# A change to a kernel

A Trainium2 kernel in Tile. Each change is traced through the code before it is run; then its result is given, and at the end why.

## The inputs

From the reference program:

~~~python
D_MODEL = 1024
BATCH = 1
SEQ = 1024
DEPTH = 1
CHUNK = 64
P_DIM = 256
SB_HEAD_DIM = 64
SB_WIDTH = 3 * D_MODEL // 8
SB_HEADS = SB_WIDTH // SB_HEAD_DIM
SB_QBLOCK = 128
ML_HEADS = 4
ML_WIDTH = 3 * D_MODEL // 8
ML_HEAD_DIM = ML_WIDTH // ML_HEADS
CONV_K = 4
SGU_WIDTH = D_MODEL - SB_WIDTH - ML_WIDTH
SGU_GROUPS = 4
SGU_GROUP_DIM = SGU_WIDTH // SGU_GROUPS
SGU_BLOCK = 128
IN_SPLITS = (SB_WIDTH, SB_WIDTH, SB_WIDTH, ML_WIDTH, ML_WIDTH, ML_WIDTH, ML_WIDTH, ML_HEADS, ML_HEADS, SGU_WIDTH, SGU_WIDTH)
N_IN = 3 * SB_WIDTH + 4 * ML_WIDTH + 2 * ML_HEADS + 2 * SGU_WIDTH
N_GROUPS = 4
EXPERTS_PER_GROUP = 8
N_EXPERTS = N_GROUPS * EXPERTS_PER_GROUP
TOP_K = 2
D_EXPERT = D_MODEL // 4
MOE_BLOCK = 512
EPS = 1e-6
kernel_name = "hymba_style_sb_mlstm_gmlp_hmoe_ple"
F32 = jnp.float32
~~~

The reference program's inputs, by name, type and shape:

~~~text
x: float32 [1, 1024, 1024]
p: float32 [1, 1, 1024, 256]
norm1_g: float32 [1, 1024]
w_in: float32 [1, 1024, 3208]
conv_w: float32 [1, 4, 768]
conv_b: float32 [1, 768]
igate_b: float32 [1, 4]
fgate_b: float32 [1, 4]
mnorm_g: float32 [1, 384]
sb_out_g: float32 [1, 384]
sgu_ln_g: float32 [1, 256]
sgu_ln_b: float32 [1, 256]
sgu_w: float32 [1, 4, 128, 128]
sgu_b: float32 [1, 4, 128]
sgu_out_g: float32 [1, 256]
w_out: float32 [1, 1024, 1024]
norm2_g: float32 [1, 1024]
router_gw: float32 [1, 1024, 4]
router_gb: float32 [1, 4]
router_ew: float32 [1, 1024, 32]
router_eb: float32 [1, 32]
w_gate: float32 [1, 32, 1024, 256]
w_up: float32 [1, 32, 1024, 256]
w_down: float32 [1, 32, 256, 1024]
ple_norm_g: float32 [1, 1024]
ple_gate_w: float32 [1, 1024, 1024]
ple_proj_w: float32 [1, 256, 1024]
final_g: float32 [1024]
~~~

## The kernel

This version passes the check below. Parts that the changes do not touch are left out, as marked.

~~~python
import math
from contextlib import ExitStack
import concourse.bass as bass
import concourse.tile as tile
from concourse import mybir
from concourse.bass import ds
from concourse.masks import make_identity
from concourse._compat import with_exitstack
F32 = mybir.dt.float32
F16 = mybir.dt.float16
I32 = mybir.dt.int32
AF = mybir.ActivationFunctionType
OP = mybir.AluOpType
AX = mybir.AxisListType
PSUM = bass.MemoryType.PSUM
DRAM = bass.MemoryType.DRAM
P = 128
S = 1024
D = 1024
NT = S // P
KT = D // P
EPS = 1e-6
SW = 64.0
ISW = 1.0 / SW
HA = 6
DA = 64
WA = HA * DA
HM = 4
DM = 96
WM = HM * DM
WU = 256
NG = 4
CQA, CKA, CVA = 0, 384, 768
CQB, CKB, CVB, COB = 1152, 1536, 1920, 2304
CUC = 2696
NE = 32
EPG = 8
DE = 256
CAP = 128
BIG = 1 << 20
# ... lines 41 to 46 stand in the diff
                  router_gw, router_gb, router_ew, router_eb, w_gate, w_up, w_down,
                  ple_norm_g, ple_gate_w, ple_proj_w, final_g, out, dbg=None, stop=99):
    nc = tc.nc
    dbg = dbg or {}
    def pool(c, name, bufs=1, side="left", space=None):
        kw = {"space": space} if space is not None else {"side": side, "reuse_waits": "tile"}
        return c.enter_context(tc.tile_pool(name=name, bufs=bufs, **kw))
    const = pool(ctx, "const")
    dram = pool(ctx, "dram", space=DRAM)
    ps = pool(ctx, "ps", 1, space=PSUM)
    small = pool(ctx, "small", 4)
    jk = const.tile([P, D], F16, name="jk")
    turn = {}
    def bank(which, name, dt=F32, n=512):
        i = turn.get(which, 0)
        turn[which] = i + 1
        b = which[i % len(which)]
        return ps.tile([P, n], dt, tag="b" + b, name=name)
    def tap(name, view, src):
        if name in dbg:
            nc.sync.dma_start(view(dbg[name]), src)
    def rows(src, n):
        return bass.AP(tensor=src.tensor, offset=src.offset, ap=[[0, P], [1, n]])
    def rsq(ms, n, cnt, name, tag):
        a = small.tile([P, n], F32, name=name + "a", tag=tag + "a")
        nc.vector.tensor_scalar(a, ms, 1.0 / cnt, EPS, op0=OP.mult, op1=OP.add)
# ... lines 73 to 75 left out
    def rnorm(src, n, name, tag):
        ms = small.tile([P, 1], F32, name=name, tag=tag + "m")
        nc.scalar.activation(jk[:, :n], src, AF.Square, accum_out=ms)
        return rsq(ms, 1, n, name, tag)
    def split(hi, lo, src, scale):
        nc.scalar.activation(hi, src, AF.Copy, scale=scale)
        nc.vector.scalar_tensor_tensor(lo, src, scale, hi, op0=OP.mult, op1=OP.subtract)
    def mm3(o, a, w, first, last):
        nc.tensor.matmul(o, a[0], w[0], start=first, stop=False)
        nc.tensor.matmul(o, a[0], w[1], start=False, stop=False)
        nc.tensor.matmul(o, a[1], w[0], start=False, stop=last)
# ... lines 87 to 89 left out
    ident = const.tile([P, P], F32, name="ident")
    make_identity(nc, ident)
    identh = const.tile([P, P], F16, name="identh")
    nc.vector.tensor_copy(identh, ident)
    negm = const.tile([P, P], F16, name="negm")
    nc.vector.memset(negm, 0.0)
    nc.gpsimd.affine_select(negm, negm, pattern=[[-1, P]], compare_op=OP.is_gt, fill=-60000.0,
# ... lines 97 to 101 left out
    tri = const.tile([P, P], F16, name="tri")
# ... lines 103 to 105 left out
    ones = const.tile([P, P], F16, name="ones")
    nc.vector.memset(ones, 1.0)
    one1 = const.tile([P, 1], F32, name="one1")
    nc.vector.memset(one1, 1.0)
    gy = const.tile([P, D], F32, name="gy")
    COLS = const.tile([P, NT, P], F32, name="COLS")
    gates = const.tile([P, NT, 8], F32, name="gates")
    vec = const.tile([P, 64], F32, name="vec")
    zqk = dram.tile([2 * WM, S], F32, name="zqk")
    zvb = dram.tile([S, HM * (DM + 1)], F32, name="zvb")
    zob = dram.tile([S, WM], F32, name="zob")
    zyc = dram.tile([S, WU], F32, name="zyc")
    mxd = dram.tile([HM, S], F32, name="mxd")
    dcd = dram.tile([HM, NT], F32, name="dcd")
    hn2s = dram.tile([S, 2 * D], F16, name="hn2s")
    h2s = dram.tile([S, D], F32, name="h2s")
    pps = dram.tile([S, D], F32, name="pps")
    tab = dram.tile([S * NE, 4], I32, name="tab")
    ys = dram.tile([2 * S, D], F32, name="ys")
    cL = ExitStack()
    hp = pool(cL, "hT")
    hTh = hp.tile([P, KT, S], F16, name="hTh")
# ... lines 128 to 137 stand in the diff
            for c0, cn in cols:
# ... lines 139 to 146 stand in the diff
        for k in range(KT):
            a = [w[:, k, c0:c0 + m] for w in W]
            mm3(pz[:m], a, (hTh[:, k, sl], hTl[:, k, sl]), k == 0, k == KT - 1)
        return pz
    def projN(name, W, c0, n, t):
        pz = bank("012", name)
        sl = slice(t * P, t * P + P)
        for k in range(KT):
            mm3(pz[:, :n], (hTh[:, k, sl], hTl[:, k, sl]), [w[:, k, c0:c0 + n] for w in W], k == 0, k == KT - 1)
        return pz
    with ExitStack() as cx:
        xp = pool(cx, "xp", 3, "right")
        g1 = xp.tile([P, D], F32, name="g1", bufs=1)
        vrow = xp.tile([64, P], F32, name="vrow", bufs=1)
        nc.vector.memset(vrow, 0.0)
        for t in range(NT):
            xt = xp.tile([P, D], F32, name=f"x{t}", tag="x")
            nc.sync.dma_start(xt, x[0, t * P:(t + 1) * P, :])
            if t == 0:
                nc.scalar.dma_start(g1, rows(norm1_g, D))
                WV = load_w("wv", [(CVA, WA)])
            if t == 3:
                W0 = load_w("w0", [(CQA, P), (CKA, P)])
            r = rnorm(xt, D, f"r1_{t}", "n1")
            nc.vector.scalar_tensor_tensor(xt, xt, r, g1, op0=OP.mult, op1=OP.mult)
            for k0 in (0, 4):
                pt = bank("56", f"pt{t}{k0}")
                for k in range(4):
                    nc.tensor.transpose(pt[:, k * P:(k + 1) * P], xt[:, (k0 + k) * P:(k0 + k + 1) * P], ident)
                sl = slice(t * P, t * P + P)
                split(hTh[:, k0:k0 + 4, sl], hTl[:, k0:k0 + 4, sl], pt.rearrange("p (k t) -> p k t", t=P), 1.0)
        nc.scalar.dma_start(vrow[8:16], ple_norm_g[0].rearrange("(k c) -> k c", c=P))
        nc.scalar.dma_start(vrow[16:40], conv_w[0].rearrange("j (k c) -> (j k) c", c=P))
        nc.scalar.dma_start(vrow[40:46], conv_b[0].rearrange("(k c) -> k c", c=P))
        nc.scalar.dma_start(vrow[46:50], sgu_b[0])
        for src, o, n in ((sb_out_g, 0, WA), (mnorm_g, WA, WM), (sgu_out_g, WA + WM, WU)):
            nc.gpsimd.dma_start(gy[:, o:o + n], rows(src, n))
        pv = bank("56", "pvec")
        nc.tensor.transpose(pv[:, :64], vrow, ident[:64, :64])
        nc.vector.tensor_copy(vec, pv[:, :64])
    cR = ExitStack()
# ... lines 188 to 268 stand in the diff
    nc.gpsimd.dma_start(lb, rows(sgu_ln_b, WU))
    sw = up.tile([P, NG, P], F32, name="sw")
    nc.sync.dma_start(sw, sgu_w[0].rearrange("g t s -> t g s"))
    nc.vector.memset(sw[0:64, :, 64:128], 0.0)
    swT = up.tile([P, NG, P], F32, name="swT")
    pt = bank("012", "psw")
    for g in range(NG):
        nc.tensor.transpose(pt[:, g * P:(g + 1) * P], sw[:, g, :], ident)
    nc.vector.tensor_copy(swT, pt.rearrange("p (g t) -> p g t", t=P))
    def sgu(i, u, vt):
        st = u2.tile([P, NG, 6], F32, name=f"st{i}", tag="st")
        mv = u2.tile([P, NG, 2], F32, name=f"mv{i}", tag="mv")
        for g in range(NG):
            nc.vector.bn_stats(st[:, g], vt[:, g])
            nc.vector.bn_aggr(mv[:, g], st[:, g])
        r = rsq(mv[:, :, 1], NG, 1.0, f"rs{i}", "sv")
        vn = u2.tile([P, NG, 64], F32, name=f"vn{i}", tag="vn")
        for g in range(NG):
            nc.vector.tensor_scalar(vn[:, g], vt[:, g], mv[:, g, 0:1], r[:, g:g + 1], op0=OP.subtract, op1=OP.mult)
        vf = vn.rearrange("p g d -> p (g d)")
        nc.gpsimd.tensor_tensor(vf, vf, lg, op=OP.mult)
        nc.gpsimd.tensor_tensor(vf, vf, lb, op=OP.add)
        pm = bank("012", f"pm{i}")
        for g in range(NG):
            nc.tensor.matmul(pm[:, g * 64:(g + 1) * 64], swT[:, g], vn[:, g], start=True, stop=True)
        yc = u2.tile([P, WU], F32, name=f"yc{i}", tag="yc")
        for g in range(NG):
            gs = slice(g * 64, g * 64 + 64)
            nc.vector.scalar_tensor_tensor(yc[:, gs], pm[:, gs], vec[:, 46 + g:47 + g], u[:, gs],
                                           op0=OP.add, op1=OP.mult)
        r = rnorm(yc, WU, f"ru{i}", "su")
        nc.vector.scalar_tensor_tensor(yc, yc, r, gy[:, WA + WM:], op0=OP.mult, op1=OP.mult)
        nc.sync.dma_start(zyc[i * P:(i + 1) * P, :], yc)
        tap("y", lambda d: d[i * P:(i + 1) * P, WA + WM:], yc)
    WU2 = [load_w(f"wuv{a}", [(CUC + a * WU, WU)]) for a in range(2)]
    for i0 in (0, 4):
        uv = up.tile([P, 4, 2, WU], F32, name=f"uv{i0}", tag="uv")
        for i in range(4):
            pz = bank("012", f"puv{i0 + i}")
            sl = slice((i0 + i) * P, (i0 + i + 1) * P)
            for a in range(2):
                for k in range(KT):
                    mm3(pz[:, a * WU:(a + 1) * WU], (hTh[:, k, sl], hTl[:, k, sl]), [w[:, k, :WU] for w in WU2[a]],
                        k == 0, k == KT - 1)
            nc.scalar.activation(uv[:, i].rearrange("p a n -> p (a n)"), pz, AF.Copy, scale=ISW)
        nc.scalar.activation(uv, uv, AF.Gelu_apprx_tanh)
# ... lines 315 to 354 stand in the diff
            for tp in (2, 1, 0):
                nc.vector.scalar_tensor_tensor(ca, cx_[:, tp:tp + S], cw(tp), ca, op0=OP.mult, op1=OP.add)
            sg = cx_[:, 0:S]
            nc.vector.tensor_scalar(sg, ca, -1.0, ZCLAMP, op0=OP.mult, op1=OP.min)
            nc.scalar.activation(sg, sg, AF.Exp)
            nc.scalar.activation(sg, sg, AF.Ln, bias=one1)
# ... lines 361 to 367 stand in the diff
    wol = op_.tile([P, KT, D], F16, name="wol")
    for k0 in range(0, KT, 2):
        st = op_.tile([P, 2, D], F32, name=f"wos{k0}", tag="wos")
        nc.sync.dma_start(st, w_out[0, k0 * P:(k0 + 2) * P, :].rearrange("(k q) n -> q k n", q=P))
        split(woh[:, k0:k0 + 2], wol[:, k0:k0 + 2], st, SW)
    g2 = op_.tile([P, D], F32, name="g2")
    nc.gpsimd.dma_start(g2, rows(norm2_g, D))
    wrs = op_.tile([P, KT, 36], F32, name="wrs")
    nc.sync.dma_start(wrs[:, :, 0:4], router_gw[0].rearrange("(k q) n -> q k n", q=P))
    nc.sync.dma_start(wrs[:, :, 4:36], router_ew[0].rearrange("(k q) n -> q k n", q=P))
    wr = op_.tile([P, KT, 2, 36], F16, name="wr")
    split(wr[:, :, 0], wr[:, :, 1], wrs, SW)
# ... lines 380 to 382 left out
    fill = op_.tile([P, NE * S // P // 4, 4], I32, name="fill")
# ... lines 384 to 386 left out
        nc.gpsimd.dma_start(tab.rearrange("(a q r) c -> a q r c", q=P, a=4)[a], fill)
    wi = op_.tile([P, 4], F32, name="wi")
    nc.gpsimd.iota(wi, pattern=[[-1, 4]], base=4, channel_multiplier=0, allow_small_or_imprecise_dtypes=True)
    ei = op_.tile([P, NE], F32, name="ei")
    nc.gpsimd.iota(ei, pattern=[[1, NE]], base=0, channel_multiplier=0, allow_small_or_imprecise_dtypes=True)
    vals = op_.tile([P, NT, 2, 4], I32, name="vals")
    for k in range(2):
        nc.gpsimd.iota(vals[:, :, k, 0], pattern=[[P, NT]], base=0, channel_multiplier=1)
        nc.gpsimd.iota(vals[:, :, k, 1], pattern=[[P, NT]], base=k * S, channel_multiplier=1)
    nc.gpsimd.memset(vals[:, :, :, 3:4], 0)
    vf32 = vals.bitcast(F32)
# ... lines 398 to 451 stand in the diff
        sm = lambda n, name, dt=F32: small.tile([P, n], dt, name=f"{name}{t}", tag=name)
        gm = sm(1, "gm")
        nc.vector.tensor_reduce(gm, gl, axis=AX.X, op=OP.max)
        gx = sm(4, "gx")
        nc.vector.tensor_scalar(gx, gl, gm, None, op0=OP.subtract)
        gs = sm(1, "gs")
        nc.scalar.activation(gx, gx, AF.Exp, accum_out=gs)
        eq = sm(4, "eq")
        nc.vector.scalar_tensor_tensor(eq, gl, gm, wi, op0=OP.is_equal, op1=OP.mult)
        top = sm(1, "top")
        nc.vector.tensor_reduce(top, eq, axis=AX.X, op=OP.max)
        nc.vector.tensor_scalar(eq, eq, top, -1e30, op0=OP.is_lt, op1=OP.mult)
        em = sm(NE, "em")
        nc.vector.tensor_tensor(em.rearrange("p (g e) -> p g e", e=EPG), el.rearrange("p (g e) -> p g e", e=EPG),
                                eq.unsqueeze(2).to_broadcast([P, 4, EPG]), op=OP.add)
# ... lines 467 to 475 left out
        Mh = sm(NE, "Mh", F16)
        nc.vector.tensor_tensor(Mh, M[0], M[1], op=OP.add)
        pp_ = bank("2", f"ppos{t}")[:, :NE]
        nc.tensor.matmul(pp_, tri, Mh, start=True, stop=False)
        nc.tensor.matmul(pp_, ones, Macc, start=False, stop=True)
        nc.vector.tensor_tensor(Macc, Macc, Mh, op=OP.add)
        dx = sm(1, "dx")
        nc.vector.tensor_tensor(dx, mx[:, 1:2], mx[:, 0:1], op=OP.subtract)
        nc.scalar.activation(dx, dx, AF.Exp)
        dn = sm(1, "den")
        nc.vector.scalar_tensor_tensor(dn, dx, 1.0, gs, op0=OP.add, op1=OP.mult)
        nc.vector.reciprocal(dn, dn)
        nc.vector.tensor_scalar(vf32[:, t, 0, 2:3], dn, ISW, None, op0=OP.mult)
        nc.vector.scalar_tensor_tensor(vf32[:, t, 1, 2:3], dx, ISW, dn, op0=OP.mult, op1=OP.mult)
        slot = sm(NE, "slot")
        nc.vector.scalar_tensor_tensor(slot, pp_, float(NE), ei, op0=OP.mult, op1=OP.add)
# ... lines 492 to 496 left out
        for k in range(2):
            s_ = nc.gpsimd.indirect_dma_start(
                out=tab, out_offset=bass.IndirectOffsetOnAxis(ap=si[:, k:k + 1], axis=0),
# ... lines 500 to 502 left out
            sc.append(s_)
    cM = ExitStack()
    mp = pool(cM, "mp", 1, "right")
    m2 = pool(cM, "m2", 2, "right")
    o2 = pool(cM, "o2", 2, "right")
    DC = mp.tile([DM, HM, NT], F32, name="DC")
    nc.sync.dma_start(DC, bass.AP(tensor=dcd.tensor, offset=dcd.offset, ap=[[0, DM], [1, HM * NT]]).rearrange("p (h s) -> p h s", s=NT))
    Cst = mp.tile([DM, HM, DM + 1], F32, name="Cst")
    bc = lambda a, n: a.unsqueeze(2).to_broadcast([P, HM, n])
    def mlstm(c):
        sl = slice(c * P, c * P + P)
        qk = m2.tile([DM, 2 * HM, P], F32, name=f"qk{c}", tag="qk")
        nc.sync.dma_start(qk, zqk.rearrange("(a c) s -> c a s", c=DM)[:, :, sl])
        va = m2.tile([P, HM, DM + 1], F32, name=f"va{c}", tag="va")
        nc.sync.dma_start(va.rearrange("p h d -> p (h d)"), zvb[sl, :])
        sg = m2.tile([P, WM], F32, name=f"sg{c}", tag="sg")
        nc.sync.dma_start(sg, zob[sl, :])
        WT = m2.tile([P, HM, P], F32, name=f"WT{c}", tag="WT")
        nc.sync.dma_start(WT, bass.AP(tensor=mxd.tensor, offset=mxd.offset + c * P, ap=[[0, P], [S, HM], [1, P]]))
        for h in range(HM):
            nc.vector.scalar_tensor_tensor(WT[:, h], WT[:, h], COLS[:, c, h:h + 1], wmask, op0=OP.add, op1=OP.min)
        nc.scalar.activation(WT, WT, AF.Exp)
        pS = bank("3", f"pS{c}")
# ... lines 526 to 529 left out
        pn = bank("4", f"pn{c}")
        for h in range(HM):
            nc.tensor.matmul(pn[:, h * 97:(h + 1) * 97], Pm[:, h], va[:, h], start=True, stop=True)
        nd = m2.tile([P, HM, DM + 1], F32, name=f"nd{c}", tag="nd")
        v97 = lambda a: a[:, :HM * 97].rearrange("p (h d) -> p h d", d=97)
        if c:
            pi = bank("5", f"pi{c}")
            for h in range(HM):
                nc.tensor.matmul(pi[:, h * 97:(h + 1) * 97], qk[:, h], Cst[:, h], start=True, stop=True)
            nc.vector.tensor_tensor(nd, v97(pi), bc(COLS[:, c, 64:68], DM + 1), op=OP.mult)
            nc.vector.tensor_tensor(nd, nd, v97(pn), op=OP.add)
        else:
            nc.vector.tensor_copy(nd, v97(pn))
        if c < NT - 1:
            pk = bank("7", f"pkt{c}")
            for h in range(HM):
                nc.tensor.transpose(pk[:, h * DM:(h + 1) * DM], qk[:, HM + h], ident[:DM, :DM])
            kt = m2.tile([P, HM * DM], F32, name=f"kt{c}", tag="kt")
            nc.scalar.activation(kt, pk[:, :HM * DM], AF.Copy)
            vw = m2.tile([P, HM, DM + 1], F32, name=f"vw{c}", tag="vw")
            nc.gpsimd.tensor_tensor(vw, va, bc(COLS[:, c, 32:36], DM + 1), op=OP.mult)
            pc = bank("6", f"pcs{c}")
            for h in range(HM):
                nc.tensor.matmul(pc[:DM, h * 97:(h + 1) * 97], kt[:, h * DM:(h + 1) * DM], vw[:, h], start=True, stop=True)
            if c == 0:
                nc.vector.tensor_copy(Cst, v97(pc[:DM]))
            else:
                for h in range(HM):
                    nc.vector.scalar_tensor_tensor(Cst[:, h], Cst[:, h], DC[:, h, c:c + 1], pc[:DM, h * 97:(h + 1) * 97],
                                                   op0=OP.mult, op1=OP.add)
        dn = small.tile([P, HM], F32, name=f"dn{c}", tag="dn")
        nc.vector.scalar_tensor_tensor(dn, nd[:, :, DM], -1.0, COLS[:, c, 96:100], op0=OP.mult, op1=OP.max)
        nc.vector.tensor_tensor(dn, dn, nd[:, :, DM], op=OP.max)
        rd = small.tile([P, HM], F32, name=f"rd{c}", tag="rd")
        nc.vector.reciprocal(rd, dn)
        hh = m2.tile([P, HM, DM], F32, name=f"hh{c}", tag="hh")
        nc.vector.tensor_tensor(hh, nd[:, :, 0:DM], bc(rd, DM), op=OP.mult)
        tap("hb_raw", lambda d: d[c * P:(c + 1) * P, :].rearrange("q (h d) -> q h d", d=DM), hh)
        ms = small.tile([P, HM], F32, name=f"msm{c}", tag="ms4")
        jk = m2.tile([P, HM, DM], F32, name=f"jkm{c}", tag="jkm")
        nc.gpsimd.tensor_tensor(jk, hh, hh, op=OP.mult)
        nc.vector.tensor_reduce(ms, jk, axis=AX.X, op=OP.add)
        r = rsq(ms, HM, DM, f"rm{c}", "nm")
        nc.vector.tensor_tensor(hh, hh, bc(r, DM), op=OP.mult)
# ... lines 574 to 577 left out
    def out_proj(t, yb):
        sl = slice(t * P, t * P + P)
        yc = o2.tile([P, WU], F32, name=f"ycl{t}", tag="ycl")
        nc.sync.dma_start(yc, zyc[sl, :])
        tap("y", lambda d: d[sl, WA:WA + WM], yb)
        yT = o2.tile([P, 2, KT, P], F16, name=f"yT{t}", tag="yT")
        for a, y in enumerate((ya[:, t], yb)):
            pt = bank("7", f"yt{t}{a}")
            for b in range(3):
                nc.tensor.transpose(pt[:, b * P:(b + 1) * P], y[:, b * P:(b + 1) * P], ident)
            nc.tensor.transpose(pt[:, 3 * P:], yc[:, a * P:(a + 1) * P], ident)
            split(yT[:, 0, 4 * a:4 * a + 4], yT[:, 1, 4 * a:4 * a + 4], pt.rearrange("p (k t) -> p k t", t=P), 1.0)
        xt = o2.tile([P, D], F32, name=f"xr{t}", tag="xr")
        nc.sync.dma_start(xt, x[0, sl, :])
        h2 = o2.tile([P, D], F32, name=f"h2{t}", tag="h2")
        for nh in range(2):
            ns = slice(nh * 512, nh * 512 + 512)
            po = bank("01", f"po{t}{nh}")
            for j, k in enumerate(KMAP):
                mm3(po, (yT[:, 0, j], yT[:, 1, j]), (woh[:, k, ns], wol[:, k, ns]), j == 0, j == KT - 1)
            nc.vector.scalar_tensor_tensor(h2[:, ns], po, ISW, xt[:, ns], op0=OP.mult, op1=OP.add)
        nc.sync.dma_start(h2s[sl, :], h2)
        tap("h2", lambda d: d[sl, :], h2)
        r = rnorm(h2, D, f"ro{t}", "no")
        nc.vector.scalar_tensor_tensor(xt, h2, r, g2, op0=OP.mult, op1=OP.mult)
        hl = o2.tile([P, 2, D], F16, name=f"hl{t}", tag="hl")
        nc.scalar.activation(hl[:, 0], xt, AF.Copy)
        nc.gpsimd.tensor_tensor(hl[:, 1], xt, hl[:, 0], op=OP.subtract)
        nc.sync.dma_start(hn2s[sl, :], hl.rearrange("p a n -> p (a n)"))
        hT = o2.tile([P, 2, KT, P], F16, name=f"h2T{t}", tag="h2T")
        for a in range(2):
            pt = bank("2", f"h2t{t}{a}", F16, 1024)
            for k in range(KT):
                nc.tensor.transpose(pt[:, k * P:(k + 1) * P], hl[:, a, k * P:(k + 1) * P], identh)
            (nc.vector.tensor_copy if a else nc.scalar.copy)(hT[:, a], pt.rearrange("p (k t) -> p k t", t=P))
        pr = bank("2", f"pr{t}")[:, :72].rearrange("p (a n) -> p a n", a=2)
# ... lines 614 to 618 left out
        nc.vector.tensor_reduce(ls, pr.rearrange("p a n -> p n a"), axis=AX.X, op=OP.add)
        lt = small.tile([P, 36], F32, name=f"lt{t}", tag="lt")
        nc.vector.scalar_tensor_tensor(lt, ls, ISW, rb, op0=OP.mult, op1=OP.add)
        tap("lg", lambda d: d[sl, :], lt)
        route(t, lt)
    for c in range(NT):
# ... lines 625 to 628 left out
    pcn = bank("2", "pcn")[:, :NE]
# ... lines 630 to 632 left out
    nc.vector.tensor_reduce(mxc, cnt, axis=AX.X, op=OP.max)
# ... lines 634 to 637 left out
    cM.close()
    cO.close()
    cR.close()
    ysc = []
    def expert(e, wg, wu, wd, tb, xg, wst, wx):
        tbf = tb.bitcast(F32)
        gw = [wx.tile([P, KT, 2 * DE], F16, name=f"g{a}{e}", tag=f"g{a}") for a in "hl"]
        dw = [wx.tile([P, 2, D], F16, name=f"d{a}{e}", tag=f"d{a}") for a in "hl"]
        for a, w in enumerate((wg, wu)):
            st = wst.tile([P, KT, DE], F32, name=f"gst{e}{a}", tag="wst")
            nc.sync.dma_start(st, w.rearrange("(k q) n -> q k n", q=P))
            split(gw[0][:, :, a * DE:(a + 1) * DE], gw[1][:, :, a * DE:(a + 1) * DE], st, SW)
        st = wst.tile([P, 2, D], F32, name=f"dst{e}", tag="wst")
        nc.sync.dma_start(st, wd.rearrange("(k q) n -> q k n", q=P))
        split(dw[0], dw[1], st, SW)
        nc.gpsimd.indirect_dma_start(
            out=xg.rearrange("p a k n -> p (a k n)"), out_offset=None, in_=hn2s,
            in_offset=bass.IndirectOffsetOnAxis(ap=tb[:, 0:1], axis=0),
            bounds_check=S - 1, oob_is_err=False)
        xT = wx.tile([P, 2, KT, P], F16, name=f"xT{e}", tag="xT")
        for a in range(2):
            pt = bank("01", f"xt{e}{a}", F16, 1024)
            for k in range(KT):
                nc.tensor.transpose(pt[:, k * P:(k + 1) * P], xg[:, a, k], identh)
            (nc.vector.tensor_copy if a else nc.scalar.copy)(xT[:, a], pt.rearrange("p (k t) -> p k t", t=P))
        pg = bank("23", f"pg{e}")
# ... lines 664 to 666 left out
        nc.scalar.activation(sg_, pg[:, :DE], AF.Silu, scale=ISW)
        hm = wx.tile([P, DE], F32, name=f"hm{e}", tag="hm")
        nc.vector.scalar_tensor_tensor(hm, pg[:, DE:], ISW, sg_, op0=OP.mult, op1=OP.mult)
        ph = bank("4", f"ph{e}")
        for k in range(2):
            nc.tensor.transpose(ph[:, k * P:(k + 1) * P], hm[:, k * P:(k + 1) * P], ident)
        hT = wx.tile([P, 2, 2, P], F16, name=f"hT{e}", tag="hT")
        split(hT[:, 0], hT[:, 1], ph[:, :2 * P].rearrange("p (k t) -> p k t", t=P), 1.0)
        yo = wx.tile([P, D], F32, name=f"yo{e}", tag="yo")
        for nh in range(2):
            ns = slice(nh * 512, nh * 512 + 512)
            pd = bank("56", f"pd{e}{nh}")
            for k in range(2):
                mm3(pd, (hT[:, 0, k], hT[:, 1, k]), (dw[0][:, k, ns], dw[1][:, k, ns]), k == 0, k == 1)
            nc.scalar.activation(yo[:, ns], pd, AF.Copy, scale=tbf[:, 2:3])
        s_ = nc.gpsimd.indirect_dma_start(
            out=ys, out_offset=bass.IndirectOffsetOnAxis(ap=tb[:, 1:2], axis=0),
            in_=yo, in_offset=None, bounds_check=2 * S - 1, oob_is_err=False)
        for o in ysc if e != "o" else ():
            tc.declare_no_dep(s_.ins, o.ins, reason="distinct rows")
        ysc.append(s_)
    cP = ExitStack()
    c4 = ExitStack()
    wst = pool(c4, "wst", NWST)
    with ExitStack() as cp:
        pj = pool(cp, "pj", 2, "right")
        pw = [pj.tile([P, 2, D], F16, name=f"pj{a}", bufs=1) for a in "hl"]
        st = wst.tile([P, 2, D], F32, name="pjs", tag="wst")
        nc.sync.dma_start(st, ple_proj_w[0].rearrange("(k q) n -> q k n", q=P))
        split(pw[0], pw[1], st, SW)
        for t in range(NT):
            sl = slice(t * P, t * P + P)
# ... lines 699 to 728 left out
    for k0 in range(0, KT, 2):
        st = wst.tile([P, 2, D], F32, name=f"pgs{k0}", tag="wst")
# ... lines 731 to 752 left out
    for t in range(NT):
        sl = slice(t * P, t * P + P)
# ... lines 755 to 758 left out
        pq = g5.tile([P, D], F32, name=f"pq{t}", tag="pq")
# ... lines 760 to 767 left out
        for k0 in range(0, KT, 4):
            pt = bank("01", f"h3t{t}{k0}")
# ... lines 770 to 780 left out
        nc.gpsimd.tensor_tensor(gt, gt, pq, op=OP.mult)
# ... lines 782 to 792 left out
def kernel(**inputs):
# ... lines 794 to 800 left out
    for name in _INS:
        a = _np.ascontiguousarray(inputs[name])
        arrays[f"in_{name}_dram"] = a
        args.append(nc.dram_tensor(f"in_{name}_dram", a.shape, _mybir.dt.from_np(a.dtype), kind="ExternalInput").ap())
    for i, (shape, dtype) in enumerate(_OUTS):
        dt = _mybir.dt.from_np(_np.dtype(dtype))
        args.append(nc.dram_tensor(f"out_{i}_dram", shape, dt, kind="ExternalOutput").ap())
# ... lines 808 to 812 left out
~~~

## The check

Each version is built for the chip and then run in the instruction-level simulator with its race detector on. The run must end, and the outputs must be finite and agree with the reference within bounds. A version can fail by a data race, a semaphore race, a deadlock, NaN or inf, wrong values, a read of memory that it has not written, or a refusal by the build. The simulator fills memory that was never written with NaN and refuses most reads of bytes that still belong to an earlier tile. Tile gives a tile its slot at its first write; tiles of one tag take their slots in the order in which the code first writes them, while other ready work may be reordered; a deadlock over slots is found when the kernel is built.

## Change 1, to the kernel above

~~~diff
--- before.py
+++ after.py
@@ -41,6 +41,7 @@
 ZCLAMP = 40.0
 NB = WM + 8
 NWST = 6
+FOUR = {mybir.EngineType.PE, mybir.EngineType.Activation, mybir.EngineType.DVE, mybir.EngineType.Pool}
 @with_exitstack
 def hybrid_kernel(ctx, tc, x, p, norm1_g, w_in, conv_w, conv_b, igate_b, fgate_b, mnorm_g, sb_out_g,
                   sgu_ln_g, sgu_ln_b, sgu_w, sgu_b, sgu_out_g, w_out, norm2_g,
@@ -128,10 +129,11 @@
     hTl = hp.tile([P, KT, S], F16, name="hTl")
     wp = pool(cL, "wp", 2)
     ev = pool(cL, "ev", 2)
-    def load_w(name, cols):
+    def load_w(name, cols, defer=False):
         n = sum(c[1] for c in cols)
         wh = wp.tile([P, KT, NB], F16, name=name + "h", tag="wh")
         wl = wp.tile([P, KT, NB], F16, name=name + "l", tag="wl")
+        parts = []
         for k0 in range(0, KT, 4):
             st = wp.tile([P, 4, NB], F32, name=f"{name}s{k0}", tag="wst")
             o = 0
@@ -139,8 +141,10 @@
                 nc.sync.dma_start(st[:, :, o:o + cn],
                                   w_in[0, k0 * P:(k0 + 4) * P, c0:c0 + cn].rearrange("(k q) n -> q k n", q=P))
                 o += cn
-            split(wh[:, k0:k0 + 4, :n], wl[:, k0:k0 + 4, :n], st[:, :, :n], SW)
-        return wh, wl
+            parts.append((wh[:, k0:k0 + 4, :n], wl[:, k0:k0 + 4, :n], st[:, :, :n], SW))
+            if not defer:
+                split(*parts.pop())
+        return (wh, wl, parts) if defer else (wh, wl)
     def projT(name, W, c0, m, half):
         pz = bank("012", name)
         sl = slice(half * 512, half * 512 + 512)
@@ -188,81 +192,94 @@
     yap = pool(cR, "yap", 1, "right")
     ya = yap.tile([P, NT, WA], F32, name="ya")
     cA = ExitStack()
-    qkp = pool(cA, "qkp", 2, "right")
     vp = pool(cA, "vp", 1, "right")
     V = vp.tile([P, NT, HA, 2, DA], F16, name="V")
-    at = pool(cA, "at", 2, "right")
-    def proj_qk(j, W):
-        QH = qkp.tile([P, 2, S], F16, name=f"QH{j}", tag="QH")
-        QL = qkp.tile([P, 2, S], F16, name=f"QL{j}", tag="QL")
-        KS = qkp.tile([P, 2, S], F16, name=f"KS{j}", tag="KS")
+    def late(pend, fn):
+        for f in pend:
+            f()
+        pend[:] = [fn] if fn else []
+    def proj_qk(j, W, QK, pend):
+        QH, QL, KS = QK
         A, B = slice(0, 64), slice(64, 128)
-        for half in range(2):
-            sl = slice(half * 512, half * 512 + 512)
-            pq = projT(f"pq{j}{half}", W, 0, P, half)
+        def q_out(pq, sl):
             for q, R in ((0, A), (1, B)):
                 split(QH[R, q, sl], QL[R, q, sl], pq[R], ISW)
-            pk = projT(f"pk{j}{half}", W, P, P, half)
+            for T in (QH, QL):
+                nc.sync.dma_start(T[B, 0, sl], T[A, 0, sl])
+                nc.sync.dma_start(T[A, 1, sl], T[B, 1, sl])
+        def k_out(pk, sl):
             for q, R, O in ((0, A, B), (1, B, A)):
                 nc.scalar.activation(KS[R, q, sl], pk[R], AF.Copy, scale=ISW)
                 nc.vector.scalar_tensor_tensor(KS[O, q, sl], pk[R], ISW, KS[R, q, sl],
                                                op0=OP.mult, op1=OP.subtract)
-            for T in (QH, QL):
-                nc.sync.dma_start(T[B, 0, sl], T[A, 0, sl])
-                nc.sync.dma_start(T[A, 1, sl], T[B, 1, sl])
-        return QH, QL, KS
-    def attention(j, T):
-        QH, QL, KS = T
-        for q in range(2):
-            h = 2 * j + q
-            for i in range(NT):
-                n = (i + 1) * P
-                tsl = slice(i * P, i * P + P)
-                zc = at.tile([P, S], F32, name=f"zc{h}{i}", tag="zc")
-                sp = at.tile([P, S], F32, name=f"sp{h}{i}", tag="sp")
-                cc = at.tile([P, S], F32, name=f"cc{h}{i}", tag="cc")
-                for s0 in range(0, n, 512):
-                    m = min(512, n - s0)
-                    pz = bank("34", f"z{h}{i}{s0}")
-                    nc.tensor.matmul(pz[:, :m], QH[:, q, tsl], KS[:, q, s0:s0 + m], start=True, stop=False)
-                    last = s0 + m == n
-                    nc.tensor.matmul(pz[:, :m], QL[:, q, tsl], KS[:, q, s0:s0 + m], start=False, stop=not last)
-                    if last:
-                        nc.tensor.matmul(pz[:, m - P:m], identh, negm, start=False, stop=True)
-                    nc.vector.tensor_scalar(zc[:, s0:s0 + m], pz[:, :m], 0.125, ZCLAMP, op0=OP.mult, op1=OP.min)
-                nc.scalar.activation(sp[:, :n], zc[:, :n], AF.Exp)
-                nc.scalar.activation(sp[:, :n], sp[:, :n], AF.Ln, bias=one1)
-                nc.vector.tensor_tensor_scan(cc[:, :n][:, ::-1], one1.to_broadcast([P, n]), sp[:, :n][:, ::-1],
-                                             0.0, op0=OP.mult, op1=OP.add)
-                nc.gpsimd.tensor_tensor(zc[:, :n], zc[:, :n], cc[:, :n], op=OP.subtract)
-                nc.scalar.activation(cc[:, :n], zc[:, :n], AF.Exp)
-                pa = bank("7", f"av{h}{i}")[:, :P].rearrange("p (l d) -> p l d", l=2)
-                for s0 in range(0, i + 1, 4):
-                    m = min(4, i + 1 - s0)
-                    pt = bank("56", f"at{h}{i}{s0}")
-                    for b in range(m):
-                        nc.tensor.transpose(pt[:, b * P:(b + 1) * P], cc[:, (s0 + b) * P:(s0 + b + 1) * P], ident)
-                    ah = at.tile([P, 512], F16, name=f"ah{h}{i}{s0}", tag="ah")
-                    al = at.tile([P, 512], F16, name=f"al{h}{i}{s0}", tag="al")
-                    split(ah[:, :m * P], al[:, :m * P], pt[:, :m * P], 1.0)
-                    for b in range(m):
-                        sb = s0 + b
-                        nc.tensor.matmul(pa.rearrange("p l d -> p (l d)"), ah[:, b * P:(b + 1) * P],
-                                         V[:, sb, h].rearrange("p l d -> p (l d)"), start=(sb == 0), stop=False)
-                        nc.tensor.matmul(pa[:, 0, :], al[:, b * P:(b + 1) * P], V[:, sb, h, 0, :],
-                                         start=False, stop=(sb == i))
-                nc.vector.tensor_reduce(ya[:, i, h * DA:(h + 1) * DA], pa.rearrange("p l d -> p d l"),
-                                        axis=AX.X, op=OP.add)
+        for half in range(2):
+            sl = slice(half * 512, half * 512 + 512)
+            for i, f in ((0, q_out), (1, k_out)):
+                pz = projT(f"pq{j}{half}{i}", W, i * P, P, half)
+                late(pend, lambda f=f, pz=pz, sl=sl: f(pz, sl))
+                yield
+    def qk_tiles(j):
+        return [qkp.tile([P, 2, S], F16, name=f"{n}{j}", tag=n) for n in ("QH", "QL", "KS")]
+    class Step:
+        def __init__(self, QK, h, i):
+            self.QK, self.h, self.i, self.n = QK, h, i, (i + 1) * P
+        def scores(self):
+            QH, QL, KS = self.QK
+            h, i, n, q = self.h, self.i, self.n, self.h % 2
+            self.zc = at.tile([P, S], F32, name=f"zc{h}{i}", tag="zc", bufs=3)
+            self.sp = at.tile([P, S], F32, name=f"sp{h}{i}", tag="sp")
+            tsl = slice(i * P, i * P + P)
+            for s0 in range(0, n, 512):
+                m = min(512, n - s0)
+                pz = bank("34", f"z{h}{i}{s0}")
+                nc.tensor.matmul(pz[:, :m], QH[:, q, tsl], KS[:, q, s0:s0 + m], start=True, stop=False)
+                last = s0 + m == n
+                nc.tensor.matmul(pz[:, :m], QL[:, q, tsl], KS[:, q, s0:s0 + m], start=False, stop=not last)
+                if last:
+                    nc.tensor.matmul(pz[:, m - P:m], identh, negm, start=False, stop=True)
+                nc.vector.tensor_scalar(self.zc[:, s0:s0 + m], pz[:, :m], 0.125, ZCLAMP, op0=OP.mult, op1=OP.min)
+            nc.scalar.activation(self.sp[:, :n], self.zc[:, :n], AF.Exp)
+            nc.scalar.activation(self.sp[:, :n], self.sp[:, :n], AF.Ln, bias=one1)
+        def sums(self):
+            n, zc = self.n, self.zc
+            cc = at.tile([P, S], F32, name=f"cc{self.h}{self.i}", tag="cc")
+            nc.vector.tensor_tensor_scan(cc[:, :n][:, ::-1], one1.to_broadcast([P, n]), self.sp[:, :n][:, ::-1],
+                                         0.0, op0=OP.mult, op1=OP.add)
+            nc.gpsimd.tensor_tensor(zc[:, :n], zc[:, :n], cc[:, :n], op=OP.subtract)
+        def weights(self):
+            nc.scalar.activation(self.zc[:, :self.n], self.zc[:, :self.n], AF.Exp)
+        def turned(self):
+            h, i = self.h, self.i
+            self.a = []
+            for s0 in range(0, i + 1, 4):
+                m = min(4, i + 1 - s0)
+                pt = bank("56", f"at{h}{i}{s0}")
+                for b in range(m):
+                    nc.tensor.transpose(pt[:, b * P:(b + 1) * P], self.zc[:, (s0 + b) * P:(s0 + b + 1) * P], ident)
+                ah = at.tile([P, 512], F16, name=f"ah{h}{i}{s0}", tag="ah", bufs=4)
+                al = at.tile([P, 512], F16, name=f"al{h}{i}{s0}", tag="al", bufs=4)
+                split(ah[:, :m * P], al[:, :m * P], pt[:, :m * P], 1.0)
+                self.a += [(ah[:, b * P:(b + 1) * P], al[:, b * P:(b + 1) * P]) for b in range(m)]
+        def values(self):
+            h, i = self.h, self.i
+            pa = bank("7", f"av{h}{i}")[:, :P].rearrange("p (l d) -> p l d", l=2)
+            for sb, (ah, al) in enumerate(self.a):
+                nc.tensor.matmul(pa.rearrange("p l d -> p (l d)"), ah, V[:, sb, h].rearrange("p l d -> p (l d)"),
+                                 start=(sb == 0), stop=False)
+                nc.tensor.matmul(pa[:, 0, :], al, V[:, sb, h, 0, :], start=False, stop=(sb == i))
+            nc.vector.tensor_reduce(ya[:, i, h * DA:(h + 1) * DA], pa.rearrange("p l d -> p d l"),
+                                    axis=AX.X, op=OP.add)
+            if h == HA - 1:
+                r = rnorm(ya[:, i], WA, f"ra{i}", "na")
+                nc.vector.scalar_tensor_tensor(ya[:, i], ya[:, i], r, gy[:, 0:WA], op0=OP.mult, op1=OP.mult)
+                tap("y", lambda d: d[i * P:(i + 1) * P, 0:WA], ya[:, i])
     for t in range(NT):
         pz = projN(f"pv{t}", WV, 0, WA, t)
         src = pz[:, :WA].rearrange("p (h d) -> p h d", d=DA)
         split(V[:, t, :, 0, :], V[:, t, :, 1, :], src, ISW)
-    attention(0, proj_qk(0, W0))
-    for j in (1, 2):
-        W = load_w(f"w{j}", [(CQA + j * P, P), (CKA + j * P, P)])
-        attention(j, proj_qk(j, W))
-    up = pool(cA, "up", 1, "right")
-    u2 = pool(cA, "u2", 2, "right")
+    cU = ExitStack()
+    up = pool(cU, "up", 1, "right")
+    u2 = pool(cU, "u2", 2, "right")
     lg = up.tile([P, WU], F32, name="lng")
     nc.gpsimd.dma_start(lg, rows(sgu_ln_g, WU))
     lb = up.tile([P, WU], F32, name="lnb")
@@ -315,40 +332,36 @@
         tc.keep_in_program_order(nc.scalar.preload_act_table_set("natural_log_exp_and_others"))
         for i in range(4):
             sgu(i0 + i, uv[:, i, 0], uv[:, i, 1].rearrange("p (g d) -> p g d", g=NG))
-    cA.close()
-    for i in range(NT):
-        r = rnorm(ya[:, i], WA, f"ra{i}", "na")
-        nc.vector.scalar_tensor_tensor(ya[:, i], ya[:, i], r, gy[:, 0:WA], op0=OP.mult, op1=OP.mult)
-        tap("y", lambda d: d[i * P:(i + 1) * P, 0:WA], ya[:, i])
-    def proj_tok(nm, c0, n):
-        W = load_w("w" + nm, [(c0, n)])
+    cU.close()
+    qkp = pool(cA, "qkp", 2, "right")
+    at = pool(cA, "at", 2, "right")
+    gr = pool(cA, "gr", 1, "right")
+    def proj_ob(W, pend):
+        def ob_out(pz, t):
+            zr = ev.tile([P, HM * (DM + 1)], F32, name=f"zob{t}", tag="zr")[:, :WM]
+            nc.vector.tensor_scalar(gates[:, t, :], pz[:, WM:WM + 8], ISW, None, op0=OP.mult)
+            nc.vector.tensor_scalar(zr, pz[:, :WM], -ISW, ZCLAMP, op0=OP.mult, op1=OP.min)
+            nc.scalar.activation(zr, zr, AF.Exp)
+            nc.scalar.activation(zr, zr, AF.Ln, bias=one1)
+            nc.scalar.activation(zr, zr, AF.Exp, scale=-1.0)
+            nc.gpsimd.tensor_tensor(zr, zr, gy[:, WA:WA + WM], op=OP.mult)
+            nc.sync.dma_start(zob[t * P:(t + 1) * P, :], zr)
         for t in range(NT):
-            pz = projN(f"p{nm}{t}", W, 0, n, t)
-            zr = ev.tile([P, HM, DM + 1], F32, name=f"z{nm}{t}", tag="zr")
-            tsl = slice(t * P, t * P + P)
-            if nm == "vb":
-                nc.vector.memset(zr[:, :, DM:], 1.0)
-                nc.scalar.activation(zr[:, :, :DM], pz[:, :WM].rearrange("p (h d) -> p h d", h=HM), AF.Copy, scale=ISW)
-                nc.sync.dma_start(zvb[tsl, :], zr.rearrange("p h d -> p (h d)"))
-            else:
-                zf = zr.rearrange("p h d -> p (h d)")[:, :WM]
-                nc.vector.tensor_scalar(gates[:, t, :], pz[:, WM:WM + 8], ISW, None, op0=OP.mult)
-                nc.vector.tensor_scalar(zf, pz[:, :WM], -ISW, ZCLAMP, op0=OP.mult, op1=OP.min)
-                nc.scalar.activation(zf, zf, AF.Exp)
-                nc.scalar.activation(zf, zf, AF.Ln, bias=one1)
-                nc.scalar.activation(zf, zf, AF.Exp, scale=-1.0)
-                nc.gpsimd.tensor_tensor(zf, zf, gy[:, WA:WA + WM], op=OP.mult)
-                nc.sync.dma_start(zob[tsl, :], zf)
-    proj_tok("ob", COB, WM + 8)
-    for b, c0 in ((0, CQB), (1, CKB)):
-        W = load_w(f"wc{b}", [(c0, WM)])
-        for j in range(3):
-            jj = 3 * b + j
-            cx_ = ev.tile([P, S + 3], F32, name=f"cx{jj}", tag="cx", bufs=1)
-            nc.vector.memset(cx_[:, 0:3], 0.0)
-            for half in range(2):
-                pz = projT(f"pc{jj}{half}", W, j * P, P, half)
-                nc.scalar.activation(cx_[:, 3 + half * 512:3 + half * 512 + 512], pz, AF.Copy, scale=ISW)
+            pz = projN(f"pob{t}", W, 0, WM + 8, t)
+            late(pend, lambda pz=pz, t=t: ob_out(pz, t))
+            yield
+    def proj_vb(W, pend):
+        def vb_out(pz, t):
+            zr = ev.tile([P, HM, DM + 1], F32, name=f"zvb{t}", tag="zr")
+            nc.vector.memset(zr[:, :, DM:], 1.0)
+            nc.scalar.activation(zr[:, :, :DM], pz[:, :WM].rearrange("p (h d) -> p h d", h=HM), AF.Copy, scale=ISW)
+            nc.sync.dma_start(zvb[t * P:(t + 1) * P, :], zr.rearrange("p h d -> p (h d)"))
+        for t in range(NT):
+            pz = projN(f"pvb{t}", W, 0, WM, t)
+            late(pend, lambda pz=pz, t=t: vb_out(pz, t))
+            yield
+    def proj_conv(b, W, pend):
+        def conv(jj, cx_):
             ca = ev.tile([P, S], F32, name=f"ca{jj}", tag="ca")
             cw = lambda tp: vec[:, 16 + 6 * tp + jj:17 + 6 * tp + jj]
             nc.vector.tensor_scalar(ca, cx_[:, 3:], cw(3), vec[:, 40 + jj:41 + jj], op0=OP.mult, op1=OP.add)
@@ -361,7 +374,142 @@
             nc.scalar.activation(sg, sg, AF.Exp, scale=-1.0)
             nc.gpsimd.tensor_tensor(ca, ca, sg, op=OP.mult)
             nc.sync.dma_start(zqk[jj * P:(jj + 1) * P, :], ca)
-    proj_tok("vb", CVB, WM)
+        def cx_out(pz, half, jj, cx_):
+            nc.scalar.activation(cx_[:, 3 + half * 512:3 + half * 512 + 512], pz, AF.Copy, scale=ISW)
+            if half:
+                conv(jj, cx_)
+        for j in range(3):
+            jj = 3 * b + j
+            cx_ = ev.tile([P, S + 3], F32, name=f"cx{jj}", tag="cx", bufs=1)
+            nc.vector.memset(cx_[:, 0:3], 0.0)
+            for half in range(2):
+                pz = projT(f"pc{jj}{half}", W, j * P, P, half)
+                late(pend, lambda pz=pz, half=half, jj=jj, cx_=cx_: cx_out(pz, half, jj, cx_))
+                yield
+    def gate_rows():
+        gb = gr.tile([HM, 2], F32, name="gb")
+        nc.sync.dma_start(gb[:, 0:1], igate_b.rearrange("o h -> h o"))
+        nc.sync.dma_start(gb[:, 1:2], fgate_b.rearrange("o h -> h o"))
+        ROWS = gr.tile([P, NT, P], F32, name="ROWS")
+        nc.gpsimd.memset(ROWS, 0.0)
+        g3 = ROWS[0:4]
+        li = g3.rearrange("p c l -> p (c l)")
+        lf = gr.tile([HM, S], F32, name="lf")
+        for q, dst in ((0, li), (1, lf)):
+            for half in range(2):
+                pt = bank("56", f"g{q}{half}")
+                for t4 in range(4):
+                    nc.tensor.transpose(pt[:HM, t4 * P:(t4 + 1) * P],
+                                        gates[:, half * 4 + t4, q * HM:(q + 1) * HM], ident)
+                nc.vector.tensor_scalar(dst[:, half * 512:half * 512 + 512], pt[:HM], gb[:, q:q + 1], None, op0=OP.add)
+                yield
+        ga = gr.tile([HM, S], F32, name="ga")
+        nc.scalar.activation(ga, lf, AF.Abs)
+        nc.scalar.activation(ga, ga, AF.Exp, scale=-1.0)
+        nc.scalar.activation(ga, ga, AF.Ln, bias=one1[:HM])
+        yield
+        nc.vector.scalar_tensor_tensor(lf, lf, 0.0, ga, op0=OP.min, op1=OP.subtract)
+        yield
+        mm = gr.tile([HM, 1 + S], F32, name="mmr")
+        nc.vector.memset(mm[:, 0:1], 0.0)
+        nc.vector.tensor_tensor_scan(mm[:, 1:], lf, li, 0.0, op0=OP.add, op1=OP.max)
+        yield
+        for c in range(NT):
+            sl = slice(c * P, c * P + P)
+            nc.vector.tensor_tensor_scan(ga[:, sl], one1[:HM].to_broadcast([HM, P]), lf[:, sl], 0.0, op0=OP.mult, op1=OP.add)
+        yield
+        r3 = lambda a: a.rearrange("p (c l) -> p c l", l=P)
+        nc.vector.tensor_tensor(g3, g3, r3(ga), op=OP.subtract)
+        yield
+        nmx = r3(lf)
+        nc.vector.tensor_tensor(nmx, r3(ga), r3(mm[:, 1:]), op=OP.subtract)
+        nc.sync.dma_start(mxd, nmx.rearrange("p c l -> p (c l)"))
+        yield
+        ti = r3(ga)
+        nc.vector.tensor_tensor(ti, g3, nmx[:, :, P - 1:P].to_broadcast([HM, NT, P]), op=OP.add)
+        yield
+        nc.scalar.activation(ROWS[32:36], ti, AF.Exp)
+        yield
+        nc.vector.tensor_tensor(ti, nmx, r3(mm[:, 0:S])[:, :, 0:1].to_broadcast([HM, NT, P]), op=OP.add)
+        yield
+        nc.scalar.activation(ti, ti, AF.Exp)
+        yield
+        nc.vector.tensor_copy(ROWS[64:68], ti)
+        nc.sync.dma_start(dcd, ti[:, :, P - 1])
+        yield
+        lsc = gr.tile([HM, 1], F32, name="lsc")
+        nc.vector.memset(lsc, 0.5 * math.log(DM))
+        nc.scalar.activation(ROWS[96:100], r3(mm[:, 1:]), AF.Exp, scale=-1.0, bias=lsc)
+        for c in range(NT):
+            pt = bank("56", f"rc{c}")
+            nc.tensor.transpose(pt[:, :P], ROWS[:, c, :], ident)
+            nc.vector.tensor_copy(COLS[:, c, :], pt[:, :P])
+            if c % 2:
+                yield
+    QKS = [qk_tiles(0)]
+    pend = []
+    for _ in proj_qk(0, W0, QKS[0], pend):
+        pass
+    late(pend, None)
+    def filler():
+        jobs = [("w1", [(CQA + P, P), (CKA + P, P)], lambda W: proj_qk(1, W, QKS[1], pend)),
+                ("w2", [(CQA + 2 * P, P), (CKA + 2 * P, P)], lambda W: proj_qk(2, W, QKS[2], pend)),
+                ("wob", [(COB, WM + 8)], lambda W: proj_ob(W, pend)),
+                ("wc0", [(CQB, WM)], lambda W: proj_conv(0, W, pend)),
+                ("wc1", [(CKB, WM)], lambda W: proj_conv(1, W, pend)),
+                ("wvb", [(CVB, WM)], lambda W: proj_vb(W, pend))]
+        W = load_w(jobs[0][0], jobs[0][1], True)
+        for p_ in W[2]:
+            split(*p_)
+        side = None
+        for n, (_, _, job) in enumerate(jobs):
+            if n < 2:
+                QKS.append(qk_tiles(n + 1))
+            nxt = None
+            for g, _ in enumerate(job(W[:2])):
+                if g == 0 and n + 1 < len(jobs):
+                    nxt = load_w(jobs[n + 1][0], jobs[n + 1][1], True)
+                if g in (2, 3) and nxt:
+                    split(*nxt[2][g - 2])
+                if side:
+                    next(side, None)
+                yield
+            if n == 2:
+                late(pend, None)
+                side = gate_rows()
+            W = nxt
+        late(pend, None)
+        if side:
+            for _ in side:
+                pass
+        yield
+    with tc.manual_schedule(engines=FOUR):
+        fill_ = filler()
+        NG_ = 2 * 4 + 8 + 12 + 8
+        weight = [1.0 + 0.6 * i for i in range(NT)] * HA
+        done, acc, total = 0, 0.0, sum(weight)
+        steps = []
+        for s_i in range(HA * NT + 3):
+            if s_i >= 2 and s_i - 2 < HA * NT:
+                steps[s_i - 2].weights()
+            if s_i < HA * NT:
+                h = s_i // NT
+                steps.append(Step(QKS[h // 2], h, s_i % NT))
+                steps[s_i].scores()
+            if s_i >= 1 and s_i - 1 < HA * NT:
+                steps[s_i - 1].sums()
+            if s_i >= 2 and s_i - 2 < HA * NT:
+                steps[s_i - 2].turned()
+            if s_i >= 3:
+                steps[s_i - 3].values()
+            if s_i < HA * NT:
+                acc += weight[s_i]
+                while done < NG_ * acc / total:
+                    next(fill_, None)
+                    done += 1
+        for _ in fill_:
+            pass
+    cA.close()
     cO = ExitStack()
     op_ = pool(cO, "op", 1, "right")
     woh = op_.tile([P, KT, D], F16, name="woh")
@@ -398,54 +546,6 @@
     Macc = op_.tile([P, NE], F16, name="Macc")
     nc.vector.memset(Macc, 0.0)
     sc = []
-    with ExitStack() as cg:
-        gr = pool(cg, "gr", 1, "right")
-        gb = gr.tile([HM, 2], F32, name="gb")
-        nc.sync.dma_start(gb[:, 0:1], igate_b.rearrange("o h -> h o"))
-        nc.sync.dma_start(gb[:, 1:2], fgate_b.rearrange("o h -> h o"))
-        li = gr.tile([HM, S], F32, name="li")
-        lf = gr.tile([HM, S], F32, name="lf")
-        for q, dst in ((0, li), (1, lf)):
-            for half in range(2):
-                pt = bank("56", f"g{q}{half}")
-                for t4 in range(4):
-                    nc.tensor.transpose(pt[:HM, t4 * P:(t4 + 1) * P],
-                                        gates[:, half * 4 + t4, q * HM:(q + 1) * HM], ident)
-                nc.vector.tensor_scalar(dst[:, half * 512:half * 512 + 512], pt[:HM], gb[:, q:q + 1], None, op0=OP.add)
-        ga = gr.tile([HM, S], F32, name="ga")
-        nc.scalar.activation(ga, lf, AF.Abs)
-        nc.scalar.activation(ga, ga, AF.Exp, scale=-1.0)
-        nc.scalar.activation(ga, ga, AF.Ln, bias=one1[:HM])
-        nc.vector.scalar_tensor_tensor(lf, lf, 0.0, ga, op0=OP.min, op1=OP.subtract)
-        mm = gr.tile([HM, 1 + S], F32, name="mmr")
-        nc.vector.memset(mm[:, 0:1], 0.0)
-        nc.vector.tensor_tensor_scan(mm[:, 1:], lf, li, 0.0, op0=OP.add, op1=OP.max)
-        rm = gr.tile([HM, NT, P], F32, name="rm")
-        nc.vector.memset(rm, 1.0)
-        nc.vector.memset(rm[:, :, 0:1], 0.0)
-        nc.vector.tensor_tensor_scan(ga, rm.rearrange("p c l -> p (c l)"), lf, 0.0, op0=OP.mult, op1=OP.add)
-        ROWS = gr.tile([P, NT, P], F32, name="ROWS")
-        nc.gpsimd.memset(ROWS, 0.0)
-        g3 = ROWS[0:4]
-        r3 = lambda a: a.rearrange("p (c l) -> p c l", l=P)
-        nc.vector.tensor_tensor(g3, r3(li), r3(ga), op=OP.subtract)
-        nmx = r3(lf)
-        nc.vector.tensor_tensor(nmx, r3(ga), r3(mm[:, 1:]), op=OP.subtract)
-        nc.sync.dma_start(mxd, nmx.rearrange("p c l -> p (c l)"))
-        nc.vector.tensor_tensor(rm, g3, nmx[:, :, P - 1:P].to_broadcast([HM, NT, P]), op=OP.add)
-        nc.scalar.activation(ROWS[32:36], rm, AF.Exp)
-        ti = r3(li)
-        nc.vector.tensor_tensor(ti, nmx, r3(mm[:, 0:S])[:, :, 0:1].to_broadcast([HM, NT, P]), op=OP.add)
-        nc.scalar.activation(ti, ti, AF.Exp)
-        nc.vector.tensor_copy(ROWS[64:68], ti)
-        nc.sync.dma_start(dcd, ti[:, :, P - 1])
-        lsc = gr.tile([HM, 1], F32, name="lsc")
-        nc.vector.memset(lsc, 0.5 * math.log(DM))
-        nc.scalar.activation(ROWS[96:100], r3(mm[:, 1:]), AF.Exp, scale=-1.0, bias=lsc)
-        for c in range(NT):
-            pt = bank("56", f"rc{c}")
-            nc.tensor.transpose(pt[:, :P], ROWS[:, c, :], ident)
-            nc.vector.tensor_copy(COLS[:, c, :], pt[:, :P])
     cL.close()
     def route(t, lt):
         gl, el = lt[:, 0:4], lt[:, 4:36]
~~~

### Trace

1. Hunks, in the diff's order.
 - Constants: `FOUR`, a set of four engine types.
 - `load_w`: gains `defer`. Tags `wh`, `wl`, `wst` in `wp` (2 bufs) are unchanged. With `defer` the splits are handed back to the caller.
 - Attention block: `proj_qk` becomes a generator, `late` delays evacuations, and `Step` splits one attention row into scores, sums, weights, turned and values. Tags `zc` (3), `sp`, `cc`, `ah`/`al` (4); banks 3, 4, 5, 6, 7. `attention(0, proj_qk(0, W0))` and the loop over j are removed from before the sgu section, whose pools move to `cU`.
 - After sgu: pools `qkp`, `at`, `gr`; generators `proj_ob`, `proj_vb`, `proj_conv` (tags `zr`, `cx`, `ca`; banks 0, 1, 2).
 - Tail of that hunk: `gate_rows` (banks 5 and 6, `COLS`, `mxd`, `dcd`), `QKS`, `filler`, and the `tc.manual_schedule` loop.
 - Last hunk: the old gate block is removed, with its `rm` and separate `li`.

2. `load_w` without `defer`. `parts.append(...)` is followed by `split(*parts.pop())`, so for k0 = 0 and 4 the split follows its own DMA as before, and `(wh, wl)` is returned. Callers `wv`, `w0` and the two `wuv` loads take this path. The splits are unchanged.

3. Lifetimes of tag `wh`, in order of first write. `wp = pool(cL, "wp", 2)` gives two slots, and `wl` runs in parallel with the same count. The loads in code order are:
 - `wv`, at t == 0 of the norm loop; read by `projN(f"pv{t}", WV, 0, WA, t)`.
 - `w0`, at t == 3: `W0 = load_w("w0", [(CQA, P), (CKA, P)])`, a line that the diff does not touch.
 - `wuv0` and `wuv1`: `WU2 = [load_w(f"wuv{a}", [(CUC + a * WU, WU)]) for a in range(2)]`, in the sgu section.
 - `w1`, `w2`, `wob`, `wc0`, `wc1`, `wvb`, in `filler`.
 Before the change, `w0` was read by `proj_qk(0, W0)` ahead of sgu, and `w1`, `w2` had likewise been consumed there. Now the only reader of `W0` is `for _ in proj_qk(0, W0, QKS[0], pend)`, which stands after `cU.close()` and so after the whole sgu section.

4. Question: do `w0`, `wuv0` and `wuv1` need to be live together in two slots? Trip by trip:
 - `wv` takes slot A and `w0` takes slot B.
 - The V projection for t = 0..7 finishes its reads of `wv`, so slot A becomes free.
 - `wuv0` takes slot A at its first split.
 - `wuv1` needs a slot at its first split. A is held by `wuv0` and B by `w0`.
 So `wuv1` waits either for the last reader of `wuv0` or for the last reader of `w0`. Both routes must be followed.

5. Route by `wuv0`. Its readers are the a = 0 matmuls for all eight token tiles:
 `for a in range(2): for k in range(KT): mm3(pz[:, a * WU:(a + 1) * WU], ..., WU2[a])`.
 Each `pz` is `bank("012", f"puv{i0 + i}")`, on tags b0, b1, b2 of `ps`, one buffer each. At most three of these tiles can hold a bank at once. `puv0`, `puv1`, `puv2` can get their a = 0 halves. The tile three later shares the first one's tag, and needs that one released by `nc.scalar.activation(uv[:, i]..., pz, AF.Copy, scale=ISW)`. That activation reads the whole `pz`, including the a = 1 half, which reads `wuv1`. So the a = 0 matmuls of the fourth tile onward wait on `wuv1`, and `wuv0` is not released before `wuv1` is written. This route is closed in a circle.

6. Route by `w0`. This part of the code is outside `tc.manual_schedule`, so other ready work may be moved ahead, and the matmuls of `proj_qk(0)` might in principle run before sgu. They write `pz = bank("012", name)` inside `projT`. The names `pq000`, `pq001`, `pq010`, `pq011` come on tags b0, b1, b2 after `puv0`..`puv7` in code order. Tiles of one tag are first written in the order in which the code writes them, so `pq000` cannot take its bank before the preceding `puv` tiles of that tag have had it and given it back. Of `puv5`, `puv6`, `puv7`, each sits on one of the three tags whatever the counter's start, so every `pq` tile is behind one of them. Each `puv` needs its a = 1 matmuls, hence `wuv1`, hence slot B, hence the `pq` matmuls. This route is a circle too.

7. Question: does some other release open slot B? A tile is released only when all its accessors are done, and `W0` is used in `projT(f"pq{j}{half}{i}", W, i * P, P, half)` for i = 0 and 1 and both halves. Half 1 is the last reader. No copy of `W0` is made. `wh` and `wl` carry no `bufs` of their own, so the pool's 2 holds. The cycle stands: the split into `wuv1` waits for `w0`, the readers of `w0` wait for the banks of `puv`, and those wait for `wuv1`. `wst` plays no part, since the two splits of `wuv0` free its two buffers and both DMAs of `wuv1` can land.

8. The deferred chain in `filler`, checked for the same pattern. For job n, the load of job n+1 is called at g == 0, and its splits come at g = 2 and 3, behind the reads of job n-1 on PE. Two are live: job n and job n+1. `wst` holds two parts, both consumed before the next load at g == 0 of the next job. `proj_qk` yields g = 0..3, so both splits happen even in the shortest job. This closes with `if g in (2, 3) and nxt`.

9. `late` and the banks. A projection is evacuated after the next one is issued, so two of three banks are live, and the third is free for the one after. With `pend` flushed before `gate_rows` starts (`late(pend, None)` at n == 2), `gates` is complete before the transposes read it. Closed.

10. `Step` order. At s_i: weights(s-2), scores(s), sums(s-1), turned(s-2), values(s-3). `zc` live at scores(s): s, s-1, s-2, which is three, and `zc` of s-3 was last read by turned(s-3) one trip earlier, so `bufs=3` suffices. `sp` live: s and s-1, two. `ah`/`al`: turned(s-2) writes up to two while values(s-3) still holds up to two, four in all. The `QKS[1]` tiles are needed at s_i = 16. By then the accumulated weight is 2 × 24.8 of 148.8, so done has reached at least 12 of 36, past the four trips of w1, and the `late` of its last piece ran on the first trip of w2. Closed.

11. Gate rows. `ga` is rescanned per chunk by `one1[:HM].to_broadcast([HM, P])`, which replaces the resetting mask `rm`. `li` is `ROWS[0:4]`, and `mm` is scanned from it before `g3` is overwritten by the subtraction. `ti = r3(ga)` is written after `nmx` and `g3` have consumed `ga`. Partition starts 32, 64 and 96 are quadrant starts. No fault here.

12. Weighing. Steps 8 to 11 close. Steps 4 to 7 leave a wait cycle among a split into `wuv1`, the `W0` matmuls and banks b0 to b2. It depends on neither timing nor data, because every possible way out is fixed by slot count or by tag order. It lies ahead of the new manual schedule, so it is met first, while slots are being assigned in the build. The forecast is a deadlock over slots, caused by moving the use of `W0` behind two further loads of a two-slot tag.

Verdict before the run: it deadlocks (chance of passing: 4 in 100).

### Result

The version deadlocked.

~~~text
DeadlockException: Deadlock detected!
Tile puv3_759 (needed by I-760, InstMatmult from kernel.py::85) is waiting for a slot of tag 'b0' of pool 'ps' (bufs=1); all of that tag's slots are held by puv0_609.
Tile w1s0_1477 (needed by I-1478, InstDMACopy from kernel.py::141) is waiting for a slot of tag 'wst' of pool 'wp' (bufs=2); all of that tag's slots are held by wuv1s0_600, wuv1s4_604.
Tile wuv1h_598 (needed by I-602, InstActivation from kernel.py::82) is waiting for a slot of tag 'wh' of pool 'wp' (bufs=2); all of that tag's slots are held by w0h_208, wuv0h_588.
If the tiles on a line above must be live at the same time, raise bufs= for their tag or give some of them another tag.
  line 908, in kernel: with _tile.TileContext(nc) as tc:
~~~

## Trying a fix

Steps 4 to 7 found it: w0h_208 and wuv0h_588 hold tag wh, wuv1h_598 waits, and puv3_759 waits behind puv0_609 on b0. W0 must load after sgu. The same early hold recurs in filler: cx's memset, bufs=1, precedes pending conv; QH2 precedes QH0's last scores.

~~~diff
--- before.py
+++ after.py
@@ -170,6 +170,4 @@
                 nc.scalar.dma_start(g1, rows(norm1_g, D))
                 WV = load_w("wv", [(CVA, WA)])
-            if t == 3:
-                W0 = load_w("w0", [(CQA, P), (CKA, P)])
             r = rnorm(xt, D, f"r1_{t}", "n1")
             nc.vector.scalar_tensor_tensor(xt, xt, r, g1, op0=OP.mult, op1=OP.mult)
@@ -376,4 +374,6 @@
             nc.sync.dma_start(zqk[jj * P:(jj + 1) * P, :], ca)
         def cx_out(pz, half, jj, cx_):
+            if not half:
+                nc.vector.memset(cx_[:, 0:3], 0.0)
             nc.scalar.activation(cx_[:, 3 + half * 512:3 + half * 512 + 512], pz, AF.Copy, scale=ISW)
             if half:
@@ -382,5 +382,4 @@
             jj = 3 * b + j
             cx_ = ev.tile([P, S + 3], F32, name=f"cx{jj}", tag="cx", bufs=1)
-            nc.vector.memset(cx_[:, 0:3], 0.0)
             for half in range(2):
                 pz = projT(f"pc{jj}{half}", W, j * P, P, half)
@@ -447,4 +446,5 @@
             if c % 2:
                 yield
+    W0 = load_w("w0", [(CQA, P), (CKA, P)])
     QKS = [qk_tiles(0)]
     pend = []
@@ -454,6 +454,6 @@
     def filler():
         jobs = [("w1", [(CQA + P, P), (CKA + P, P)], lambda W: proj_qk(1, W, QKS[1], pend)),
+                ("wob", [(COB, WM + 8)], lambda W: proj_ob(W, pend)),
                 ("w2", [(CQA + 2 * P, P), (CKA + 2 * P, P)], lambda W: proj_qk(2, W, QKS[2], pend)),
-                ("wob", [(COB, WM + 8)], lambda W: proj_ob(W, pend)),
                 ("wc0", [(CQB, WM)], lambda W: proj_conv(0, W, pend)),
                 ("wc1", [(CKB, WM)], lambda W: proj_conv(1, W, pend)),
~~~

wuv0 and wuv1 get both slots, and w0 follows. The cx memset now follows the earlier conv. With wob second, QKS[2] is first written on trip 14, after s_i = 15 has read QKS[0] and with two slots enough; it is complete by trip 17, before s_i = 32. Gates remain complete before gate_rows. No space is added, but the right-hand pools and manual order have never passed a build, so a further hidden fault remains possible. Chance of passing: 77 in 100.

The patched version passed the check.

The run confirms the patch as a whole: the build assigns every slot, and the simulator finds no race or wrong value. It was not run on a chip. Moving the `W0` load cures the reported cycle and leaves the new schedule in place. The sentence "W0 must load after sgu" is stricter than the rule: a third slot or separate tags for `wh` and `wl`, where space allows, would break this cycle too, but no run tried that. It gives up the load's early start in the norm loop, and `w2` now follows `wob`. No run tested the `cx` memset or the job order alone, so neither hunk is proven necessary.

## Why change 1 failed

A slot comes free only when every reader of its tile is done, and tiles of one tag are first written in code order. The second rule is the check's, and the message supplies the holders. Before the change, the matmuls that read `W0` stood ahead of the sgu section in code, so its slot and their banks were free of any wait on the two `wuv` loads.

On a chip. The build stops while the instructions are being ordered, so no program exists and nothing reaches a chip.

The trace in hindsight. The verdict before the run was right, and by the true cause. Steps 4 to 7 decided it, and they hold.

Gaps remain behind "Steps 8 to 11 close". Step 10 tests `QKS[1]` but not `QKS[2]`: `qkp` has two buffers, and in the failing order `QH2` is first written on filler trip 6, at `s_i` = 7, while steps 8 to 15 still read `QKS[0]`. In the patched version that write falls on trip 14, at `s_i` = 18. Steps 8 and 9 skip `cx`, `bufs=1`, whose next memset in the failing version precedes the delayed reads of the old tile. Both are likely further deadlocks if `manual_schedule` keeps code order, whose meaning is not printed. No run showed either, since the patched version mends both together with the first fault.

To carry over. When a change moves the last reader of a tile past other code that loads tiles of the same tag, count the tiles of that tag live at each load against `bufs`, and follow what each holder's readers wait for, PSUM tags included.
